# A change to a kernel

A Trainium2 kernel in Tile. Each change is traced through the code before it is run; then its result is given, and at the end why.

## The inputs

From the reference program:

~~~python
D_MODEL = 1024
BATCH = 1
SEQ = 1024
DEPTH = 2
DEC_BATCH = 1
DEC_SEQ = 32
PAST_LEN = 512
CHUNK = 64
Q_BLOCK = 128
N_MIXERS = 2
N_SSD = (DEPTH + 1) // 2
N_SB = DEPTH // 2
SSD_EXPAND = 2
D_INNER = SSD_EXPAND * D_MODEL
SSD_HEADDIM = 64
SSD_HEADS = D_INNER // SSD_HEADDIM
SSD_GROUPS = 8
SSD_HPG = SSD_HEADS // SSD_GROUPS
SSD_STATE = 128
SSD_CONV = 4
CONV_DIM = D_INNER + 2 * SSD_GROUPS * SSD_STATE
D_IN_PROJ = 2 * D_INNER + 2 * SSD_GROUPS * SSD_STATE + SSD_HEADS
SB_HEADS = 16
SB_HEADDIM = D_MODEL // SB_HEADS
SB_SCALE = 1.0 / math.sqrt(SB_HEADDIM)
D_FF = 4 * D_MODEL
EPS = 1e-6
kernel_name = 'hybrid_ssd_stickbreaking_stream_step'
_first_inputs = setup_inputs
_narrow_inputs = setup_inputs
~~~

The reference program's inputs, by name, type and shape:

~~~text
x_prompt: float32 [1, 1024, 1024]
x_sample: float32 [1, 32, 1024]
state_ssm: float32 [1, 1, 32, 64, 128]
state_conv: float32 [1, 1, 3, 4096]
cache_k: float32 [1, 1, 512, 16, 64]
cache_v: float32 [1, 1, 512, 16, 64]
norm_mix: float32 [2, 1024]
norm_mlp: float32 [2, 1024]
ssd_in_w: float32 [1, 1024, 6176]
ssd_conv_w: float32 [1, 4, 4096]
ssd_conv_b: float32 [1, 4096]
ssd_dt_bias: float32 [1, 32]
ssd_a_log: float32 [1, 32]
ssd_d: float32 [1, 32]
ssd_norm_w: float32 [1, 2048]
ssd_out_w: float32 [1, 2048, 1024]
sb_qkv_w: float32 [1, 1024, 3072]
sb_q_gain: float32 [1, 64]
sb_k_gain: float32 [1, 64]
sb_out_w: float32 [1, 1024, 1024]
mlp_up: float32 [2, 1024, 4096]
mlp_down: float32 [2, 4096, 1024]
~~~

## The kernel

This version passes the check below. Parts that the changes do not touch are left out, as marked.

~~~python
from contextlib import ExitStack
import concourse.bass as bass
import concourse.tile as tile
from concourse import mybir
from concourse._compat import with_exitstack
F32 = mybir.dt.float32
F32R = mybir.dt.float32r
BF16 = mybir.dt.bfloat16
AF = mybir.ActivationFunctionType
ALU = mybir.AluOpType
PSUM = bass.MemoryType.PSUM
D = 1024
SEQ = 1024
DEC = 32
T = SEQ + DEC
KD = D // 128
NG = 3
GW = T // NG
GRP = [slice(g * GW, (g + 1) * GW) for g in range(NG)]
# ... lines 20 to 25 left out
C_NMIX = 512
C_NMLP = C_NMIX + 16
# ... lines 28 to 33 left out
C_NW = C_DS + 16
C_QG = C_NW + 16
C_KG = C_QG + 1
C_HALF = C_KG + 1
NC_COLS = C_HALF + 4
def weave(main, side, lead=0):
    n, m = len(main), len(side)
    j = 0
    for i, f in enumerate(main):
        f()
        want = max(i + 1 - lead, 0) * m // (n - lead)
        while j < want:
            side[j]()
            j += 1
    while j < m:
        side[j]()
        j += 1
def late(make, n):
    box = []
    def go(i):
        if i == 0:
            box.extend(make())
            assert len(box) == n, len(box)
        box[i]()
    return [lambda i=i: go(i) for i in range(n)]
@with_exitstack
def hybrid_step(ctx: ExitStack, tc: tile.TileContext, xt, cst, cbf, w_in, w_out, w_up0, w_dn0, w_qkv, w_o,
                w_up1, w_dn1, ssm0, ck, cv, y_o, pssm_o, sssm_o, conv_o, pk_o, v_o):
    nc = tc.nc
    ve, sc, gp, te = nc.vector, nc.scalar, nc.gpsimd, nc.tensor
    dma = nc.sync.dma_start
    cp = ctx.enter_context(tc.tile_pool(name="cp", bufs=1))
    ap = ctx.enter_context(tc.tile_pool(name="ap", bufs=1))
    wp = ctx.enter_context(tc.tile_pool(name="wp", bufs=1))
    hx = ctx.enter_context(tc.tile_pool(name="hx", bufs=1))
    dp = ctx.enter_context(tc.tile_pool(name="dp", bufs=1, space=bass.MemoryType.DRAM))
    cs = cp.tile([128, NC_COLS], F32, name="cs", tag="cs")
    cb16 = cp.tile([128, 320], BF16, name="cb16", tag="cb16")
    ident = cs[:, C_ID:C_ID + 128]
    ones = cs[:, C_ONES:C_ONES + 128]
    blk = cs[:, C_BLK:C_BLK + 128]
    def col(c, n=1):
        return cs[:, c:c + n]
    rstd = ap.tile([128, T], F32, name="rstd", tag="rstd")
    xg = {}
    rota = {"ws": [0, 1], "wh": [0, 1, 2], "wl": [0, 1, 2]}
    def wtile(kind, dt, name):
        n = rota[kind].pop(0)
# ... lines 82 to 92 stand in the diff
        ve.tensor_tensor(lo, st, hi.bitcast(F32), op=ALU.subtract)
        return hi, lo
    def gemm(src, xs, pp, evac, name, f0=0, w=None, tag="g", gmajor=False, mid=None, step=4):
        box = {}
        nk = len(xs)
        def start():
            box["w"] = w() if callable(w) else load_w(src, name)
            box["ps"] = [pp.tile([128, 512], F32, name=f"ps_{name}_{g}", tag=tag) for g in range(NG)]
        def kstep(k):
            if k == 0:
                start()
            wh, wl = box["w"]
            xh, xl = xs[k]
            c = k * (1024 // nk) + f0
            for i, (a, b) in enumerate(((wh, xh), (wh, xl), (wl, xh))):
                for g in range(NG):
                    te.matmul(box["ps"][g][:, :GW], a[:, c:c + 128], b[:, GRP[g]],
                              start=(k == 0 and i == 0), stop=(k == nk - 1 and i == 2))
            if k == nk - 1:
                if mid:
                    mid()
                for g in range(NG):
                    evac(g, box["ps"][g][:, :GW])
        def gstep(g, k0):
            if k0 == 0:
                if g == 0:
                    box["w"] = w() if callable(w) else load_w(src, name)
                box["ps"] = pp.tile([128, 512], F32, name=f"ps_{name}_{g}", tag=tag)
            wh, wl = box["w"]
            for k in range(k0, min(k0 + step, nk)):
                xh, xl = xs[k]
                c = k * (1024 // nk) + f0
                for i, (a, b) in enumerate(((wh, xh), (wh, xl), (wl, xh))):
                    te.matmul(box["ps"][:, :GW], a[:, c:c + 128], b[:, GRP[g]],
                              start=(k == 0 and i == 0), stop=(k == nk - 1 and i == 2))
            if k0 + step >= nk:
                evac(g, box["ps"][:, :GW])
        if gmajor:
            return [lambda g=g, k=k: gstep(g, k) for g in range(NG) for k in range(0, nk, step)]
        return [lambda k=k: kstep(k) for k in range(nk)]
    def run(thunks):
        for f in thunks:
            f()
    def xsplit(d, x, gain, name):
        h = ap.tile([128, T], F32R, name=f"xh_{name}", tag=f"xh{d}")
        l = ap.tile([128, T], F32R, name=f"xl_{name}", tag=f"xl{d}")
        if gain is None:
            sc.activation(h, x, AF.Copy)
            ve.tensor_tensor(l, x, h.bitcast(F32), op=ALU.subtract)
        else:
            sc.activation(h, x, AF.Copy, scale=gain)
            ve.scalar_tensor_tensor(l, x, gain, h.bitcast(F32), op0=ALU.mult, op1=ALU.subtract)
        xg[d] = (h, l)
    def newton(pss, n, out, m):
        for g, ps in enumerate(pss):
            ve.tensor_scalar(m[:, GRP[g]], ps[:, :GW], 1.0 / n, EPS, op0=ALU.mult, op1=ALU.add)
        rsqrt((m, out))
    def rsqrt(*pairs):
        for m, out in pairs:
            sc.activation(out, m, AF.Ln)
        for m, out in pairs:
            sc.activation(out, out, AF.Exp, scale=-0.5)
        for m, out in pairs:
            ve.scalar_tensor_tensor(m, m, -0.5, out, op0=ALU.mult, op1=ALU.mult)
            ve.tensor_tensor(m, m, out, op=ALU.mult)
            ve.scalar_tensor_tensor(out, m, 1.5, out, op0=ALU.add, op1=ALU.mult)
    def colsum(pp, tag, lhs, x, name):
        out = []
        for g in range(NG):
            ps = pp.tile([128, 512], F32, name=f"ss_{name}{g}", tag=tag)
            te.matmul(ps[:, :GW], lhs, x[:, GRP[g]], start=True, stop=True)
            out.append(ps)
        return out
    class Norm:
# ... lines 167 to 169 left out
        def scratch(self, name):
            return self.tp.tile([128, T], F32, name=f"{name}_{self.name}", tag=self.tag, bufs=self.bufs)
        def add(self, d, x, sq=None, add=None):
            xsplit(d, x, col(self.gain + d), f"{self.name}{d}")
# ... lines 174 to 178 left out
            else:
                sc.activation(s, x, AF.Square)
            if self.n:
                (add or (ve if self.n == KD - 1 else gp)).tensor_tensor(self.acc, self.acc, s, op=ALU.add)
            self.n += 1
        def finish(self, pp, tag="g"):
            newton(colsum(pp, tag, ones, self.acc, self.name), D, rstd, self.acc)
    def ssd_layer():
# ... lines 187 to 189 left out
        st = ExitStack()
        with st:
            sp = st.enter_context(tc.tile_pool(name="sp", bufs=1))
            qp = st.enter_context(tc.tile_pool(name="qp", bufs=2))
            first = ExitStack()
            pg = first.enter_context(tc.tile_pool(name="p0", bufs=6, space=PSUM))
            p1 = first.enter_context(tc.tile_pool(name="p1", bufs=2, space=PSUM))
# ... lines 197 to 200 left out
            w48 = load_w(w_in[48], "i48")
            nm = Norm(C_NMIX, qp, "n0", tag="cv")
            for d in range(KD):
                x = hx.tile([128, T], F32, name=f"x0_{d}", tag=f"h{d}")
                dma(x, xt[d])
                if d == 0:
                    dma(cs, cst)
                nm.add(d, x, gp if d % 2 else sc, ve)
            dma(cb16, cbf)
            SW = 288
# ... lines 211 to 214 left out
            def P32(n):
                return qp.tile([128, SW], F32, name=n, tag=n, bufs=1)
            v, dt, u, s, s2, q, acs, rs = (P32(n) for n in ("dtv", "dt", "dtu", "dts", "dts2", "dtq", "acs", "rs"))
            ve.memset(v[:, 256:SW], 0.0)
            def dt_evac(g, ps):
                t0, t1 = g * GW, (g + 1) * GW
                for sg in range(5):
                    lo, hi = max(256 * sg, t0), min(256 * sg + 256, t1, T)
                    if lo < hi:
                        p0, c0 = (32 * sg, lo - 256 * sg) if sg < 4 else (0, lo - 768)
                        ve.tensor_tensor(v[p0:p0 + 32, c0:c0 + hi - lo], ps[96:128, lo - t0:hi - t0],
                                         rstd[96:128, lo:hi], op=ALU.mult)
            def dt_chain():
                na = qp.tile([128, 1], F32, name="na", tag="na", bufs=1)
                sc.activation(na, col(C_AL), AF.Exp)
                sc.activation(v, v, AF.Identity, bias=col(C_DTB))
                sc.activation(u, v, AF.Abs)
                sc.activation(u, u, AF.Exp, scale=-1.0)
                ve.tensor_scalar(s, u, 2.0, None, op0=ALU.add)
                ve.reciprocal(s, s)
                ve.tensor_tensor(s, s, u, op=ALU.mult)
                sc.activation(s2, s, AF.Square)
                ve.tensor_scalar(q, s2, 2.0 / 17, 2.0 / 15, op0=ALU.mult, op1=ALU.add)
                for c in (13, 11, 9, 7, 5, 3, 1):
                    ve.tensor_tensor(q, q, s2, op=ALU.mult)
                    ve.tensor_scalar(q, q, 2.0 / c, None, op0=ALU.add)
                ve.tensor_tensor(q, q, s, op=ALU.mult)
                ve.scalar_tensor_tensor(dt, v, 0.0, q, op0=ALU.max, op1=ALU.add)
                ve.tensor_scalar(u, dt, na[:, 0:1], -1.0, op0=ALU.mult, op1=ALU.mult)
                gp.memset(rs, 1.0)
                for c in range(3):
                    gp.memset(rs[:, 128 * c:128 * c + 1], 0.0)
# ... lines 247 to 277 left out
            def conv_tile(g, kind):
# ... lines 279 to 283 left out
                def evac(gi, ps):
# ... lines 285 to 309 left out
            def z_tile(g, j):
                fi = 6 * g + 4 + j
                box = {}
                def slot():
                    if g == 7:
                        return hx.tile([128, T], F32, name=f"z_{g}{j}", tag=f"h{j}")
                    return qp.tile([128, T], F32, name=f"z_{g}{j}", tag=f"z{j}", bufs=1)
                def evac(gi, ps):
# ... lines 318 to 321 left out
                    if gi == NG - 1:
                        t = qp.tile([128, T + 6], F32, name=f"zt_{g}{j}", tag="cv", bufs=2)
                        sc.activation(t[:, :T], z, AF.Tanh)
                        ve.scalar_tensor_tensor(z, t[:, :T], 1.0, z, op0=ALU.add, op1=ALU.mult)
                        slots[g, f"z{j}"] = z
                return gemm(w_in[fi], [xg[k] for k in range(KD)], pg, evac, f"i{fi}", gmajor=True)
            def scan_thunks(g):
                out = []
                box = {}
                def stage_a(c):
                    w = 128 if c < 8 else 32
                    tk = slice(128 * c, 128 * c + w)
                    B, C, x0, x1 = (slots[g, k] for k in ("B", "C", "x0", "x1"))
                    ab = qp.tile([128, 4, 128], F32, name=f"ab_{g}_{c}", tag="ab", bufs=3)
                    dma(ab[:, :, :w], acs_d[4 * g:4 * g + 4, tk].partition_broadcast(128))
                    A = pa.tile([128, 512], F32, name=f"pa_{g}_{c}", tag="pa", bufs=2)
# ... lines 338 to 341 left out
                    cbm = qp.tile([128, 128], F32, name=f"cbm_{g}_{c}", tag="cbm")
                    ve.tensor_tensor(cbm[0:w, :w], A[0:w, 0:w], cs[0:w, C_MASK:C_MASK + w], op=ALU.mult)
                    L = qp.tile([128, 4, 128], F32, name=f"L_{g}_{c}", tag="L")
                    for h in range(4):
                        ve.tensor_scalar(L[0:w, h, :w], ab[0:w, h, :w], naT[0:w, c, 4 * g + h:4 * g + h + 1], 0.0,
                                         op0=ALU.add, op1=ALU.min)
                    sc.activation(L[0:w, :, :w], L[0:w, :, :w], AF.Exp)
                    ve.tensor_tensor(L[0:w, :, :w], L[0:w, :, :w], cbm[0:w, None, :w].to_broadcast([w, 4, w]), op=ALU.mult)
                    xd = qp.tile([128, 2, 256], F32, name=f"xd_{g}_{c}", tag="xd")
                    xv = A[0:w, 128:384].rearrange("p (h d) -> p h d", d=64)
                    for i, src in enumerate((dtT, ddT)):
                        ve.tensor_tensor(xd[0:w, i, :].rearrange("p (h d) -> p h d", d=64), xv,
                                         src[0:w, c, 4 * g:4 * g + 4, None].to_broadcast([w, 4, 64]), op=ALU.mult)
                    bt = qp.tile([128, 128], F32, name=f"bt_{g}_{c}", tag="bt")
                    sc.activation(bt[0:w, :], A[0:w, 384:512], AF.Copy)
# ... lines 357 to 361 left out
                def stage_b(c):
                    w = 128 if c < 8 else 32
                    tk = slice(128 * c, 128 * c + w)
                    L, xd, bt, ce = box.pop(c)
                    if c == 8:
                        h = qp.tile([128, 256], F32, name=f"h0_{g}", tag="hst", bufs=3)
                        dma(h, ssm0[g])
# ... lines 369 to 372 left out
                    Bp = pa.tile([128, 512], F32, name=f"pb_{g}_{c}", tag="pb", bufs=2)
                    te.matmul(Bp[:, 256:512], bt[0:w, :], xd[0:w, 1, :], start=True, stop=True)
                    for hd in range(4):
                        o = Bp[64 * (hd % 2):64 * (hd % 2) + 64, 128 * (hd // 2):128 * (hd // 2) + w]
                        te.matmul(o, xd[0:w, 0, 64 * hd:64 * hd + 64], L[0:w, hd, :w], start=True, stop=(h is None))
                        if h is not None:
                            te.matmul(o, h[:, 64 * hd:64 * hd + 64], ce[:, hd, :w], start=False, stop=True)
                    hn = qp.tile([128, 256], F32, name=f"h_{g}_{c}", tag="hst", bufs=3)
                    if h is None:
                        ve.tensor_copy(hn, Bp[:, 256:512])
                    else:
                        ht = qp.tile([128, 256], F32, name=f"ht_{g}_{c}", tag="ht", bufs=1)
                        gp.tensor_tensor(ht.rearrange("p (h d) -> p h d", d=64), h.rearrange("p (h d) -> p h d", d=64),
                                         een[:, 4 * g:4 * g + 4, c, None].to_broadcast([128, 4, 64]), op=ALU.mult)
                        ve.tensor_tensor(hn, ht, Bp[:, 256:512], op=ALU.add)
                    for j in range(2):
                        x = slots[g, f"x{j}"]
                        ve.scalar_tensor_tensor(x[:, tk], x[:, tk], col(C_DS + 2 * g + j), Bp[:, 128 * j:128 * j + w],
                                                op0=ALU.mult, op1=ALU.add)
                    box["h"] = hn
                    if c == 7:
                        dma(pssm_o[g], hn)
                    if c == 8:
                        dma(sssm_o[g], hn)
                for c in range(9):
                    out.append(lambda c=c: stage_a(c))
                    if c > 0:
                        out.append(lambda c=c: stage_b(c - 1))
                out.append(lambda: stage_b(8))
                return out
            def gate(g):
                ys = [slots[g, f"x{j}"] for j in range(2)]
                box = {}
                def scratch(n):
                    return qp.tile([128, T + 6], F32, name=f"{n}_{g}", tag="cv", bufs=2)[:, :T]
                def a():
                    box["s"] = [scratch(f"gs{j}") for j in range(2)]
                    for j in range(2):
                        gp.tensor_tensor(ys[j], ys[j], slots[g, f"z{j}"], op=ALU.mult)
                        sc.activation(box["s"][j], ys[j], AF.Square)
                    gp.tensor_tensor(box["s"][0], box["s"][0], box["s"][1], op=ALU.add)
                def b():
                    newton(colsum(pa, "pb", ones, box["s"][0], f"g{g}"), 256, box["s"][1], box["s"][0])
                def c():
                    for j in range(2):
                        ve.scalar_tensor_tensor(ys[j], ys[j], col(C_NW + 2 * g + j), box["s"][1],
                                                op0=ALU.mult, op1=ALU.mult)
                        dma(yn_d[2 * g + j], ys[j])
                return [a, b, c]
            run(gemm(None, [xg[k] for k in range(KD)], pg, dt_evac, "dt", w=lambda: w48, mid=lambda: nm.finish(p1)))
            run(conv_tile(0, "B"))
            run(conv_tile(0, "C"))
            dt_chain()
            run(conv_tile(0, "x0"))
            run(conv_tile(0, "x1"))
            dt_tokens()
            first.close()
            pg = st.enter_context(tc.tile_pool(name="pg", bufs=4, space=PSUM, reuse_waits="tile"))
            pa = st.enter_context(tc.tile_pool(name="pa", bufs=2, space=PSUM, reuse_waits="tile"))
# ... lines 432 to 443 left out
            dma(conv_o, cvo)
            gt = gate(7)
            gt[0]()
            X = load_x(xt, (2, 3, 4, 5, 0, 1, 6, 7))
            main = []
            for b in range(2):
                main += late(lambda b=b: down_block(w_out[b], load_o(yn_d, b, sp, lambda i: f"pre{i % 2}", 1), X, pg,
                                                    f"o{b}", gmajor=True), 24)
            run(main[:5] + gt[1:2] + main[5:10] + gt[2:] + main[10:])
        return yn_d, X
    def mlp_pools(st, stp, name):
        mp = st.enter_context(tc.tile_pool(name=f"mp{name}", bufs=2, reuse_waits="tile"))
        pp = stp.enter_context(tc.tile_pool(name=f"pp{name}", bufs=8, space=PSUM, reuse_waits="tile"))
        return mp, pp
    def accum(X, d, name, scaled=None, add=None):
        def f(g, ps):
            if scaled:
                v = scaled.tile([128, GW], F32, name=f"sx_{name}{d}{g}", tag="v", bufs=3)
                ve.tensor_tensor(v, ps, rstd[:, GRP[g]], op=ALU.mult)
                add.tensor_tensor(X[d][:, GRP[g]], X[d][:, GRP[g]], v, op=ALU.add)
# ... lines 464 to 475 stand in the diff
                d = 2 * dpair + j
                out += gemm(None, xs, pp, accum(X, d, name, scaled, add), f"{name}_{d}", f0=128 * j,
                            w=lambda dpair=dpair, j=j: weights(dpair, j), gmajor=gmajor, step=step)
                if done:
                    out.append(lambda d=d: done(d))
        return out
    def mlp(X, nm, w_up, w_dn, mp, pp, name, done):
        mids = {}
        def up(f):
            def evac(g, ps):
                if g == 0:
                    mids[f] = (mp.tile([128, T], F32R, name=f"mh_{name}{f}", tag="mh", bufs=6),
                               mp.tile([128, T], F32R, name=f"ml_{name}{f}", tag="ml", bufs=6))
                h, l = mids[f]
                v = mp.tile([128, GW], F32, name=f"v_{name}{f}{g}", tag="v", bufs=3)
                sc.activation(v, ps, AF.Relu)
                sc.activation(h[:, GRP[g]], v, AF.Square)
                gp.tensor_tensor(v, v, v, op=ALU.mult)
                ve.tensor_tensor(l[:, GRP[g]], v, h[:, GRP[g]].bitcast(F32), op=ALU.subtract)
            run(gemm(w_up[f], [xg[k] for k in range(KD)], pp, evac, f"u{name}{f}"))
        for f in range(6):
            up(f)
            if f == 1:
                nm.finish(pp)
                sc.activation(rstd, rstd, AF.Square)
        for b in range(8):
            run(down_block(w_dn[b], [mids[4 * b + i] for i in range(4)], X, pp, f"d{name}{b}",
                           done if b == 7 else None, scaled=mp, add=gp if b < 7 else ve))
            for f in range(4 * b + 6, min(4 * b + 10, 32)):
                up(f)
    def attention(o_d, x_d, aa, pp, close_pp, k0):
        at = aa.enter_context(tc.tile_pool(name="at", bufs=1, reuse_waits="tile"))
        pools = {}
        xs = [xg[k] for k in range(KD)]
        data = {}
# ... lines 511 to 516 stand in the diff
        def operand(hp, n, name):
            pool, tag = places[n + 6 * (hp % 2)]
            return pool.tile([128, SEQ], F32R, name=name, tag=tag)
        def project(hp, j, first=False):
            box = {"r": k0}
            nm = f"{'kqv'[j]}{hp}"
            def stat_tile(shape, name):
                return (pools["w"].tile(shape, F32, name=name, tag="w") if pools else
                        pp.tile(shape, F32, name=name, tag="g"))
            def evac(g, ps):
                if j == 1:
                    q_evac(g, ps)
                else:
                    if g == 0:
                        box["r"] = at.tile([128, T], F32, name=f"raw_{nm}", tag="raw", bufs=2)
                    ve.tensor_tensor(box["r"][:, GRP[g]], ps, rstd[:, GRP[g]], op=ALU.mult)
# ... lines 533 to 542 stand in the diff
                    data[hp, j] = [tuple(operand(hp, n + hd, f"q_{nm}{hd}{n}") for n in (2, 4)) for hd in range(2)]
                    qs = at.tile([128, 2 * DEC], F32, name=f"qs_{hp}", tag="qs", bufs=2)
                    gp.memset(qs, 0.0)
                    data[hp, "qs"] = qs
                sc.activation(box["sq"][:, GRP[g]], ps, AF.Square)
                n = min(GW, SEQ - g * GW)
                t = slice(g * GW, g * GW + n)
                for hd, (h, l) in enumerate(data[hp, j]):
                    a, b = (slice(64 * i, 64 * i + 64) for i in (hd, 1 - hd))
                    sc.activation(h[a, t], ps[a, :n], AF.Copy)
                    ve.tensor_tensor(l[a, t], ps[a, :n], h[a, t].bitcast(F32), op=ALU.subtract)
                    if g == NG - 1:
                        ve.tensor_scalar(data[hp, "qs"][a, DEC * hd:DEC * hd + DEC], ps[a, n:], col(C_QG)[a], None,
                                         op0=ALU.mult)
                        dma(h[b].bitcast(F32), h[a].bitcast(F32))
                        dma(l[b].bitcast(F32), l[a].bitcast(F32))
            def vparts():
                r = box["r"]
                V = at.tile([128, 9, 128], F32, name=f"V_{hp}", tag="V", bufs=2)
                data[hp, "V"] = V
                def tr(c0, n):
                    ps = stat_tile([128, 4, 128], f"vt_{hp}{c0}")
                    w = 32 if c0 == 8 else 128
                    for c in range(c0, c0 + n):
                        te.transpose(ps[0:w, c - c0, :], r[:, 128 * c:128 * c + w], ident)
# ... lines 568 to 574 stand in the diff
                gp.memset(m, 1.0)
                def stat():
                    ps = stat_tile([128, 512], f"ss_{nm}")
                    for c in range(8):
                        te.matmul(ps[:, 2 * c:2 * c + 2], box["sq"][:, 128 * c:128 * c + 128], blk[:, 0:128:64],
                                  start=True, stop=True)
                    for hd in range(2):
                        te.matmul(ps[32 * hd:32 * hd + 32, 16:17], box["sq"][:, SEQ:], blk[:, 64 * hd:64 * hd + 1],
# ... lines 583 to 595 stand in the diff
                rs = at.tile([128, T], F32, name=f"rs_{nm}", tag="rs", bufs=1)
                def stat(g):
# ... lines 598 to 631 stand in the diff
            return b
        class Unit:
            def __init__(self, hp, i, h):
                self.hp, self.i, self.h = hp, i, h
                self.cost = 0.375 * (i + 1) + 0.1
                self.pieces = [(c0, min(4, i + 1 - c0)) for c0 in range(0, i + 1, 4)]
                self.ps, self.wt = {}, {}
            def scores(self):
                hp, i, h = self.hp, self.i, self.h
                k, (qh, ql) = data[hp, 0][h], data[hp, 1][h]
                W = 128 * (i + 1)
                nz = 1 if W <= 512 else 2
                n = W // nz
                qb = slice(128 * i, 128 * i + 128)
                zs = []
                for pc in range(nz):
                    z = pools["z"].tile([128, 512], F32, name=f"z_{hp}{i}{h}{pc}", tag="z")
                    nn = max(n, 256)
                    kc = slice(pc * n, pc * n + nn)
# ... lines 651 to 654 left out
                    zs.append((z, n))
                self.b = stick(zs, W, 128, f"{hp}{i}{h}", data[hp, "scale"][:, :, 2 * i + h:2 * i + h + 1])
            def transposes(self, c0, n):
                nm = f"{self.hp}{self.i}{self.h}{c0}"
                ps = pools["w"].tile([128, 4, 128], F32, name=f"wt_{nm}", tag="w")
                for c in range(n):
                    te.transpose(ps[:, c, :], self.b[:, 128 * (c0 + c):128 * (c0 + c) + 128], ident)
                wt = at.tile([128, 4, 128], F32, name=f"wts_{nm}", tag="wt", bufs=4)
                if c0 == 0:
                    sc.activation(wt[:, :n, :], ps[:, :n, :], AF.Copy)
# ... lines 665 to 667 left out
            def products(self, c0, n):
                hp, i, h = self.hp, self.i, self.h
                V = data[hp, "V"]
                if h == 0 and c0 == 0:
                    data[hp, "o"] = pools["o"].tile([128, 512], F32, name=f"o_{hp}{i}", tag="o")
                o = data[hp, "o"]
# ... lines 674 to 676 left out
                if h == 1 and c0 + n == i + 1:
                    O = at.tile([128, 128], F32, name=f"O_{hp}{i}", tag="O", bufs=2)
                    sc.activation(O, o[:, :128], AF.Copy)
                    dma(o_d[hp, :, 128 * i:128 * i + 128], O)
        class Sample:
            cost = 4.0
# ... lines 683 to 685 left out
            def scores(self):
                hp = self.hp
                k = at.tile([128, PAST], F32, name=f"ck_{hp}", tag="ck", bufs=1)
                dma(k, ck[hp])
                self.cv = at.tile([128, 4, 128], F32, name=f"cv_{hp}", tag="cvs", bufs=1)
                dma(self.cv, cv[hp])
                z0 = pools["z"].tile([128, 512], F32, name=f"zs_{hp}", tag="z")
                z1 = pools["z"].tile([128, 512], F32, name=f"zt_{hp}", tag="z")
                qs = data[hp, "qs"]
                te.matmul(z0[0:64, :PAST], qs, k, start=True, stop=True)
                te.matmul(z1[0:64, :DEC], qs, data[hp, "ks"], start=True, stop=False)
                te.matmul(z1[0:64, :DEC], cb16[:, 0:64], cb16[:, 256:288], start=False, stop=True)
                self.b = stick([(z0, PAST), (z1, DEC)], PAST + DEC, 64, f"s{hp}",
                               data[hp, "scale"][:, :, 16:17])
            def transposes(self, c0, n):
                hp = self.hp
                ps = pools["w"].tile([128, 8, 64], F32, name=f"wt_s{hp}", tag="w")
                for c in range(5):
                    w = 128 if c < 4 else DEC
                    te.transpose(ps[0:w, c, :], self.b[0:64, 128 * c:128 * c + w], ident[0:64, 0:64])
                self.wt = at.tile([128, 5, 64], F32, name=f"wts_s{hp}", tag="wt", bufs=4)
                sc.activation(self.wt[:, 0:4, :], ps[:, 0:4, :], AF.Copy)
                sc.activation(self.wt[0:DEC, 4, :], ps[0:DEC, 4, :], AF.Copy)
            def products(self, c0, n):
                hp, wt = self.hp, self.wt
                o = pools["o"].tile([128, 512], F32, name=f"o_s{hp}", tag="o")
                for c in range(4):
                    te.matmul(o[:, :64], self.cv[:, c, :], wt[:, c, :], start=(c == 0), stop=False)
                te.matmul(o[:, :64], data[hp, "V"][0:DEC, 8, :], wt[0:DEC, 4, :], start=False, stop=True)
                O = at.tile([128, DEC], F32, name=f"Os_{hp}", tag="Os", bufs=2)
                for h in range(2):
# ... lines 717 to 726 stand in the diff
            for hd in range(2):
                te.matmul(ps[32 * hd:32 * hd + 32, 16:17], rstd[0:1, SEQ:], ones[0:1, 0:1], start=True, stop=True)
            em = at.tile([128, 17], F32, name="em", tag="em")
            gp.memset(em, 1.0)
            for r, c in ((128, slice(0, 16)), (64, slice(16, 17))):
# ... lines 732 to 756 stand in the diff
        prev = None
        def out(u):
            while (u.hp, "ready") not in data:
# ... lines 760 to 802 stand in the diff
    def load_x(src, order):
        X = [hx.tile([128, T], F32, name=f"X_{src.tensor.name}{d}", tag=f"h{order[d]}") for d in range(KD)]
        for d in range(KD):
            dma(X[d], src[d])
        return X
    def load_o(src, b, tp, tag, bufs=2, mids=False):
        xs = []
        for i in range(4):
            y = tp.tile([128, T], F32, name=f"yl_{tp.name}{b}{i}", tag=tag(i) if callable(tag) else tag, bufs=bufs)
            dma(y, src[4 * b + i])
            if mids:
                xs.append((tp.tile([128, T], F32R, name=f"yh_{tp.name}{b}{i}", tag="mh", bufs=6),
                           tp.tile([128, T], F32R, name=f"yo_{tp.name}{b}{i}", tag="ml", bufs=6)))
                sc.activation(xs[i][0], y, AF.Copy)
                ve.tensor_tensor(xs[i][1], y, xs[i][0].bitcast(F32), op=ALU.subtract)
            else:
                xsplit(4 * (b % 2) + i, y, None, f"y{b}{i}")
                xs.append(xg[4 * (b % 2) + i])
        return xs
    yn_d, X = ssd_layer()
    x_d = dp.tile([KD, 128, T], F32, name="x_d", tag="x_d")
    o_d = dp.tile([KD, 128, T], F32, name="o_d", tag="o_d")
    stp = ExitStack()
    with ExitStack() as st:
        mp, pp = mlp_pools(st, stp, "a")
        nm = Norm(C_NMLP, mp, "n1")
        nm2 = Norm(C_NMIX + 8, mp, "n2")
        for b in range(2, 4):
            run(down_block(w_out[b], load_o(yn_d, b, mp, "sq", mids=b == 3), X, pp, f"o{b}",
                           (lambda d: nm.add(d, X[d])) if b == 3 else None))
        def done(d):
            dma(x_d[d], X[d])
            nm2.add(d, X[d])
        mlp(X, nm, w_up0, w_dn0, mp, pp, "a", done)
        k0 = hx.tile([128, T], F32, name="raw_k0", tag="h6")
        run(gemm(w_qkv[0], [xg[k] for k in range(KD)], pp,
                 lambda g, ps: ve.tensor_tensor(k0[:, GRP[g]], ps, rstd[:, GRP[g]], op=ALU.mult), "k0",
                 mid=lambda: nm2.finish(pp)))
    with ExitStack() as st:
        X = attention(o_d, x_d, st, pp, stp.close, k0)
    with ExitStack() as st:
        mp, pp = mlp_pools(st, st, "b")
        nm = Norm(C_NMLP + 8, mp, "n3")
        run(down_block(w_o[1], load_o(o_d, 1, mp, "sq", mids=True), X, pp, "p1", lambda d: nm.add(d, X[d])))
        mlp(X, nm, w_up1, w_dn1, mp, pp, "b", lambda d: dma(y_o[d], X[d]))
def _layout(i):
# ... lines 849 to 858 left out
    a["xt"] = np.ascontiguousarray(x.T).reshape(KD, 128, T)
# ... lines 860 to 874 left out
    c[:, C_QG] = np.tile(i["sb_q_gain"][0], 2)
    c[:, C_KG] = np.tile(i["sb_k_gain"][0], 2)
# ... lines 877 to 884 left out
    for g in range(8):
        for s in (4096 + 128 * g, 5120 + 128 * g, 2048 + 256 * g, 2176 + 256 * g, 256 * g, 256 * g + 128):
            f.append(w[:, s:s + 128])
    f.append(w[:, 6048:6176])
# ... lines 889 to 891 left out
    a["w_qkv"] = tiles(qkv, 8, 128)[0]
    a["w_o"] = tiles(i["sb_out_w"][0], 4, 256)
# ... lines 894 to 900 left out
_INS = ["xt", "cst", "cbf", "w_in", "w_out", "w_up0", "w_dn0", "w_qkv", "w_o", "w_up1", "w_dn1", "ssm0", "ck", "cv"]
_OUTS = {"y": (KD, 128, T), "pssm": (8, 128, 256), "sssm": (8, 128, 256), "conv": (128, 32, 6),
         "pk": (8, 128, T), "v": (8, 128, T)}
def kernel(**inputs):
# ... lines 905 to 910 left out
    for n in _INS:
        arrays[f"in_{n}"] = lay[n]
        args.append(nc.dram_tensor(f"in_{n}", lay[n].shape, mybir.dt.from_np(lay[n].dtype), kind="ExternalInput").ap())
    for n, s in _OUTS.items():
        args.append(nc.dram_tensor(f"out_{n}", s, F32, kind="ExternalOutput").ap())
# ... lines 916 to 919 left out
def _unlay(o):
# ... lines 921 to 926 left out
    ps, ss = (c(o[n].transpose(0, 2, 1)).reshape(1, 1, 32, 64, 128) for n in ("pssm", "sssm"))
    heads = (1, 1, -1, 16, 64)
    return (c(y[None, :SEQ]), c(y[None, SEQ:]), ps, c(conv[None, None, 0:3]),
            c(k[:SEQ]).reshape(heads), c(v[:SEQ]).reshape(heads), ss, c(conv[None, None, 3:6]),
            c(k[SEQ:]).reshape(heads), c(v[SEQ:]).reshape(heads))
~~~

## The check

Each version is built for the chip and then run in the instruction-level simulator with its race detector on. The run must end, and the outputs must be finite and agree with the reference within bounds. A version can fail by a data race, a semaphore race, a deadlock, NaN or inf, wrong values, a read of memory that it has not written, or a refusal by the build. The simulator fills memory that was never written with NaN and refuses most reads of bytes that still belong to an earlier tile. Tile gives a tile its slot at its first write; tiles of one tag take their slots in the order in which the code first writes them, while other ready work may be reordered; a deadlock over slots is found when the kernel is built.

## Change 1, to the kernel above

~~~diff
--- before.py
+++ after.py
@@ -82,11 +82,10 @@
         rota[kind].append(n)
         return wp.tile([128, 1024], dt, name=f"{kind}_{name}", tag=f"{kind}{n}")
     def load_w(src, name):
-        if isinstance(src, bass.AP):
-            st = wtile("ws", F32, name)
-            dma(st, src)
-        else:
-            st = src
+        st = wtile("ws", F32, name)
+        dma(st, src)
+        return split_w(st, name)
+    def split_w(st, name):
         hi = wtile("wh", F32R, name)
         lo = wtile("wl", F32R, name)
         sc.activation(hi, st, AF.Copy)
@@ -464,12 +463,12 @@
             else:
                 ve.tensor_tensor(X[d][:, GRP[g]], X[d][:, GRP[g]], ps, op=ALU.add)
         return f
-    def down_block(src, xs, X, pp, name, done=None, gmajor=False, step=4, scaled=None, add=None):
+    def down_block(src, xs, X, pp, name, done=None, gmajor=False, step=4, scaled=None, add=None, take=None):
         out = []
         box = {}
         def weights(dpair, j):
             if j == 0:
-                box["w"] = load_w(src[dpair], f"{name}_{dpair}")
+                box["w"] = take() if take else load_w(src[dpair], f"{name}_{dpair}")
             return box["w"]
         for dpair in range(4):
             for j in range(2):
@@ -511,6 +510,26 @@
         extras = []
         done = [0]
         spare = [(kind, rota[kind].pop()) for kind in ("wh", "wl", "ws")]
+        todo = [(w_qkv[3 * hp + j], f"{hp}{j}") for hp, j in
+                [(0, 1), (0, 2), (1, 0)] + [t for hp in range(1, 8) for t in ((hp, 1), (hp, 2), (hp + 1, 0))][:-1]]
+        todo += [(w_o[0, i], f"p{i}") for i in range(4)]
+        staged, ready = [], []
+        def fetch():
+            if todo:
+                src, name = todo.pop(0)
+                st = wtile("ws", F32, name)
+                dma(st, src)
+                staged.append((st, name))
+        def split():
+            if staged:
+                ready.append(split_w(*staged.pop(0)))
+                fetch()
+        def later(n, *fs):
+            extras.extend((done[0] + n, f) for f in fs)
+            extras.sort(key=lambda e: e[0])
+        def take(n=10):
+            later(n, split)
+            return ready.pop(0)
         h = [(hx, f"h{i}") for i in range(8)]
         w = [(wp, f"{kind}{i}") for kind, i in spare]
         places = h[:5] + w[:1] + h[5:] + w[1:] + [(at, "qx")]
@@ -533,10 +552,10 @@
                 if g == NG - 1:
                     parts = (kparts, qparts, vparts)[j]()
                     if first:
-                        data[hp, j, "parts"] = parts
+                        data[hp, j, "parts"] = [f for _, f in parts]
                     else:
-                        parts[0]()
-                        extras.extend((done[0] + 3, f) for f in parts[1:])
+                        for n, f in parts:
+                            later(n, f)
             def q_evac(g, ps):
                 if g == 0:
                     box["sq"] = at.tile([128, T], F32, name=f"sq_{nm}", tag="sqq", bufs=1)
@@ -568,7 +587,7 @@
                     sc.activation(V[0:w, c0:c0 + n, :], ps[0:w, :n, :], AF.Copy)
                     if c0 == 8:
                         data[hp, "ready"] = True
-                return [lambda: dma(v_o[hp], r), lambda: tr(0, 4), lambda: tr(4, 4), lambda: tr(8, 1)]
+                return [(0, lambda: dma(v_o[hp], r)), (2, lambda: tr(0, 4)), (3, lambda: tr(4, 4)), (4, lambda: tr(8, 1))]
             def qparts():
                 m, t = (at.tile([128, 17], F32, name=f"{n}_{nm}", tag=n, bufs=2) for n in ("qm", "qt"))
                 sn = at.tile([128, 2, 17], F32, name=f"qn_{nm}", tag="qn", bufs=2)
@@ -583,13 +602,12 @@
                                   start=True, stop=True)
                     for r, c in ((128, slice(0, 16)), (64, slice(16, 17))):
                         ve.scalar_tensor_tensor(m[0:r, c], ps[0:r, c], 1.0 / 64, em[0:r, c], op0=ALU.mult, op1=ALU.add)
-                    km, krs = data[hp, 0, "rms"]
-                    rsqrt((m, t), (km, krs))
+                def norm():
+                    rsqrt((m, t), data[hp, 0, "rms"])
                     for i, f in enumerate((-0.125, 0.125)):
                         ve.tensor_scalar(sn[:, i, :], t, f, None, op0=ALU.mult)
                     data[hp, "scale"] = sn
-                    data[hp, 0, "rest"]()
-                return [stat]
+                return [(2, stat), (3, norm)] + [(11 + i, f) for i, f in enumerate(data[hp, 0, "rest"])]
             def kparts():
                 r = box["r"]
                 m = at.tile([128, T], F32, name=f"sq_{nm}", tag="sq", bufs=1)
@@ -598,34 +616,35 @@
                     ps = stat_tile([128, 512], f"ss_{nm}{g}")
                     te.matmul(ps[:, :GW], blk, m[:, GRP[g]], start=True, stop=True)
                     ve.tensor_scalar(m[:, GRP[g]], ps[:, :GW], 1.0 / 64, EPS, op0=ALU.mult, op1=ALU.add)
-                def rest():
-                    ve.scalar_tensor_tensor(r, r, col(C_KG), rs, op0=ALU.mult, op1=ALU.mult)
-                    data[hp, 0] = []
-                    for hd in range(2):
-                        a, b = (slice(64 * i, 64 * i + 64) for i in (hd, 1 - hd))
-                        h = operand(hp, hd, f"k_{nm}{hd}")
-                        sc.activation(h[a], r[a, :SEQ], AF.Copy, scale=col(C_QG)[a])
-                        ve.scalar_tensor_tensor(h[b], r[a, :SEQ], col(C_QG)[a], h[a].bitcast(F32),
-                                                op0=ALU.mult, op1=ALU.subtract)
-                        data[hp, 0].append(h)
-                    dma(pk_o[hp], r)
-                    ks = at.tile([128, DEC], F32, name=f"ks_{hp}", tag="ks", bufs=2)
-                    ve.tensor_copy(ks, r[:, SEQ:])
-                    data[hp, "ks"] = ks
+                def rest(hd):
+                    if hd == 0:
+                        ve.scalar_tensor_tensor(r, r, col(C_KG), rs, op0=ALU.mult, op1=ALU.mult)
+                        dma(pk_o[hp], r)
+                        ks = at.tile([128, DEC], F32, name=f"ks_{hp}", tag="ks", bufs=2)
+                        ve.tensor_copy(ks, r[:, SEQ:])
+                        data[hp, "ks"] = ks
+                        data[hp, 0] = []
+                    a, b = (slice(64 * i, 64 * i + 64) for i in (hd, 1 - hd))
+                    h = operand(hp, hd, f"k_{nm}{hd}")
+                    sc.activation(h[a], r[a, :SEQ], AF.Copy, scale=col(C_QG)[a])
+                    ve.scalar_tensor_tensor(h[b], r[a, :SEQ], col(C_QG)[a], h[a].bitcast(F32),
+                                            op0=ALU.mult, op1=ALU.subtract)
+                    data[hp, 0].append(h)
                 data[hp, 0, "rms"] = (m, rs)
-                data[hp, 0, "rest"] = rest
-                return [lambda: sc.activation(m, r, AF.Square)] + [lambda g=g: stat(g) for g in range(NG)]
+                data[hp, 0, "rest"] = [lambda: rest(0), lambda: rest(1)]
+                return [(1, lambda: sc.activation(m, r, AF.Square))] + [(3 + g, lambda g=g: stat(g)) for g in range(NG)]
             if hp == j == 0:
-                return kparts()
-            return gemm(w_qkv[3 * hp + j], xs, pp if first else pools["g"], evac, nm, gmajor=not first, step=1)
+                return [f for _, f in kparts()]
+            return gemm(None, xs, pp if first else pools["g"], evac, nm, w=(lambda: ready.pop(0)) if first else take,
+                        gmajor=not first, step=1)
         def stick(z, W, np_, nm, sn):
             p = at.tile([128, SEQ], F32, name=f"p_{nm}", tag="p", bufs=2)
             b = at.tile([128, SEQ], F32, name=f"b_{nm}", tag="b", bufs=3)
-            c = 0
-            for ps, w in z:
-                sc.activation(p[0:np_, c:c + w], ps[0:np_, :w], AF.Sigmoid, scale=sn[0:np_, 0])
-                sc.activation(b[0:np_, c:c + w], ps[0:np_, :w], AF.Sigmoid, scale=sn[0:np_, 1])
-                c += w
+            for t, f in ((p, 0), (b, 1)):
+                c = 0
+                for ps, w in z:
+                    sc.activation(t[0:np_, c:c + w], ps[0:np_, :w], AF.Sigmoid, scale=sn[0:np_, f])
+                    c += w
             ve.tensor_tensor_scan(p[0:np_, 1:W][:, ::-1], p[0:np_, 1:W][:, ::-1], p[0:np_, 1:W][:, ::-1], 1.0,
                                   op0=ALU.mult, op1=ALU.bypass)
             gp.tensor_tensor(b[0:np_, 0:W - 1], b[0:np_, 0:W - 1], p[0:np_, 1:W], op=ALU.mult)
@@ -717,10 +736,13 @@
                     r = slice(64 * h, 64 * h + 64)
                     sc.activation(O[r], o[r, DEC * h:DEC * h + DEC], AF.Copy)
                 dma(o_d[hp, :, SEQ:], O)
-        with tc.manual_schedule(engines={mybir.EngineType.PE}):
+        fetch()
+        split()
+        with tc.manual_schedule(engines={mybir.EngineType.PE, mybir.EngineType.Activation}):
             kp = project(0, 0, True)
             run(project(0, 1, True))
             kp[0]()
+            split()
             ps = pp.tile([128, 512], F32, name="ps_em", tag="g")
             for c in range(8):
                 te.matmul(ps[:, 2 * c:2 * c + 2], rstd[0:1, 128 * c:128 * c + 128], ones[0:1, 0:2], start=True, stop=True)
@@ -732,25 +754,30 @@
                 sc.activation(em[0:r, c], ps[0:r, c], AF.Square, scale=EPS ** -0.5)
             ve.reciprocal(em, em)
             gv = project(0, 2, True)
-            run(gv[:1] + kp[1:] + data[0, 1, "parts"] + gv[1:])
-            run(project(1, 0, True))
+            qp = data[0, 1, "parts"]
+            run(gv[:1] + kp[1:] + qp[:2] + [split] + gv[1:])
+            run(qp[2:])
+            run(project(1, 0, True) + [split])
             close_pp()
             for n, b in (("g", 2), ("z", 3), ("w", 2), ("o", 1)):
                 pools[n] = aa.enter_context(tc.tile_pool(name=f"at{n}", bufs=b, space=PSUM, reuse_waits="tile"))
-        extras += [(3, f) for f in data[1, 0, "parts"]]
+        for n, f in enumerate(data[1, 0, "parts"]):
+            later(3 + n, f)
         units = []
         for hp in range(8):
             units += [Sample(hp)] + [Unit(hp, i, h) for i in range(8) for h in range(2)]
         per = len(units) // 8
         STEP = 0.447
         X = []
-        def fill(steps, n):
-            for _ in range(min(n, len(steps))):
-                while extras and extras[0][0] <= done[0]:
+        steps = []
+        for hp in range(1, 8):
+            for h, j in ((hp, 1), (hp, 2), (hp + 1, 0)):
+                if h < 8:
+                    steps += late(lambda h=h, j=j: project(h, j), NG * KD)
+        def fill(n):
+            for _ in range(n):
+                if extras and extras[0][0] <= done[0]:
                     extras.pop(0)[1]()
-                    if steps:
-                        steps.pop(0)()
-                        done[0] += 1
                 if steps:
                     steps.pop(0)()
                     done[0] += 1
@@ -760,43 +787,43 @@
                 extras.pop(0)[1]()
             for pc in u.pieces:
                 u.products(*pc)
-        with tc.manual_schedule(engines={mybir.EngineType.PE}):
+        with tc.manual_schedule(engines={mybir.EngineType.PE, mybir.EngineType.Activation}):
             units[0].scores()
             units[1].scores()
-            run(data[0, 2, "parts"][:3])
-            extras.insert(0, (2, data[0, 2, "parts"][3]))
+            first = data[0, 2, "parts"]
+            run(first[:3])
+            later(2, first[3])
             for hp in range(8):
                 mine = units[per * hp:per * hp + per]
                 if hp < 7:
-                    steps = project(hp + 1, 1) + project(hp + 1, 2) + (project(hp + 2, 0) if hp < 6 else [])
+                    share = round(len(steps) / (7 - hp))
                 else:
                     X += load_x(x_d, range(8))
-                    steps = down_block(w_o[0], load_o(o_d, 0, at, "raw", 2), X, pools["g"], "p0", gmajor=True, step=1)
-                later = steps[48:] if hp == 7 else []
-                steps = steps[:48] if hp == 7 else steps
-                all_steps, given, spent = len(steps), 0, 0.0
-                total = sum(u.cost for u in mine) + STEP * all_steps
+                    steps += down_block(None, load_o(o_d, 0, at, "raw", 2), X, pools["g"], "p0", gmajor=True, step=1,
+                                        take=lambda: take(20))
+                    share = 60
+                given, spent = 0, 0.0
+                total = sum(u.cost for u in mine) + STEP * share
                 for n, u in enumerate(mine):
                     if per * hp + n + 2 < len(units):
                         units[per * hp + n + 2].scores()
                     spent += u.cost
                     want = round((total * (n + 1) / per - spent) / STEP)
-                    k = max(0, min(want, all_steps) - given)
+                    k = max(0, min(want, share) - given)
+                    if n == per - 1:
+                        k = share - given
                     given += k
-                    fill(steps, k // 2)
+                    fill(k // 2)
                     for pc in u.pieces:
                         u.transposes(*pc)
-                    fill(steps, k - k // 2)
+                    fill(k - k // 2)
                     if prev:
                         out(prev)
                     prev = u
-                if hp == 7:
-                    fill(steps, 4)
-                    out(prev)
-                steps += later
-                fill(steps, len(steps))
-            for _, f in extras:
-                f()
+            fill(4)
+            out(prev)
+            while steps or extras:
+                fill(1)
         for kind, n in spare:
             rota[kind].append(n)
         return X
~~~

### Trace

1. The diff, hunk by hunk.
 - `load_w` always stages a `ws` tile; new `split_w` writes `wh`/`wl`.
 - `down_block` gains `take`.
 - `todo`, `staged`, `ready`, `fetch`, `split`, `later` and `take` are new.
 - `evac` queues parts with delays; `vparts`, `qparts` and `kparts` return (delay, f) pairs; `rest` is cut in two by `hd`.
 - `stick` writes all of `p`, then all of `b`.
 - The manual order now also covers Activation.
 - `steps` is one list over all heads; `fill` runs at most one extra per step; `share` replaces per-head lists; the tail is `while steps or extras`.

2. Does `todo` name the weights in the order they are consumed? It holds (0,1),(0,2),(1,0), then per hp (hp,1),(hp,2),(hp+1,0). The slice `[:-1]` binds to the comprehension and drops (8,0); then come four `w_o[0, i]`. The steps run (1,1),(1,2),(2,0)...(7,1),(7,2), then dpair 0..3. Prologue: `fetch();split()` gives ready=[01], staged=(0,2). `project(0,1,True)` pops 01. The next `split` gives [02], popped at `gv[:1]`. The split after `qp[:2]` gives [10]; the one after `project(1,0,True)` gives [11]. The orders agree.

3. Is there room in the weight slots? `spare` removes one of each, leaving ws 1, wh 2, wl 2. `split` runs `split_w` before `fetch`, so the next `ws` DMA waits only for reads already emitted. Step 0 takes 11 and queues a split at 10, writing 12 into the slot of (1,0), whose matmuls are earlier on PE. In the down block, take at step 480 and split at 500 put p1 in the slot of (7,2), finished at 479. The split at 524 reuses p0's slot, last read at 503. No ACT instruction waits on a later matmul.

4. Can `ready` be empty at a take? The split is due at +10 with the next take at +24 (+20 against +24 for `w_o`). A projection adds about five extras per 24 steps, one is run per step, and the sort is stable. The backlog is one or two, so it is not empty.

5. Shares. There are 20 projections × 24 = 480 steps. Rounds: 480/7→69, 411/6=68.5→68, 343/5→69, 274/4→68, 206/3→69, 137/2→68, then 69. Head hp+1's q occupies steps 72hp..72hp+23, so `rest` is due at 72hp+34 and +35. For hp=0 the head starts at 0 and needs 35. For hp=6 it starts at 411 and needs 467. Unit costs total 32.6, total = 32.6+30.84 = 63.44. After n=14, spent is 26.4 and want = (55.98−26.4)/0.447 ≈ 66, so done = 477 before `Sample(7).scores()` at n=15. `ks`, `scale` and both k operands exist by then.

6. Could `load_x` claim h5..h7 before head 7's operands do, putting them in the wrong order? `rest` of head 7 runs near done 467, inside hp=6; `q_evac` writes its h7 operand even earlier. `load_x` follows at hp=7. X[0..4] wait for head 6's scores; X[5..7] wait for head 7's. The share of 60 steps is 5 d × 12, so d=5 starts only after every scores call. Its evacuation waits on nothing still to come on PE.

7. In the other direction, is a head's operand set overwritten early? Head hp+1 shares places with hp−1. Its q is first written at step 72hp+7, while loop hp begins near 68.6hp, so all scores of hp−1 are already issued. `V` (bufs 2) is written from about 72hp+49, after the last hp−1 products at loop hp, n=0. `sq` and `rs` with bufs 1 are read by `norm` and `rest(0)` before the next head's writes.

8. The sharpest question under fixed ACT order: `load_o(o_d, 0, at, "raw", 2)` is emitted at hp=7, while v7's raw tile still has its transposes queued (step 479 is the last step of hp=6, parts due 479, 481, 482, 483). The ACT copies of y0..y3 precede the copies that evacuate those transposes. If y1 had to have v7's slot, it would wait for tr(8,1), which needs a `w` slot freed by a later ACT copy, a cycle. But the other `raw` slot was k7's, whose readers (Square, `rest`, the `pk_o` DMA) are all emitted by about done 468. y0 takes it, and y0 is read only by its own split. Tile gives slots at first write from the free ones, so y1, y2 and y3 follow y0 through that slot. Their xh/xl slots depend on PE steps up to 479, already earlier. No cycle forms.

9. ACT order in the unit loop. Scores need `z` (3), at most two per unit, freed by sigmoids earlier on ACT; writing all of `p` first holds both only until the `b` pass. `b` (3) covers n, n+1, n+2, with n−1 already transposed. `wt` (4) covers two pieces of this unit and two of the previous. `w` (2) tiles are evacuated right after the transposes; the second-piece evacuation is in left-out lines. The single `o` is copied before the next product group. `p` (2) is released by DVE and GpSimd work on earlier ACT output. Nothing points forward.

10. `stick` values: `c` restarts for each of `p` and `b`, and `f` picks −0.125 or 0.125, matching the old pair. `rsqrt((m, t), data[hp,0,"rms"])` passes the same (km, krs). k stats come first: head 1's are due 4..6 and q1's `norm` at 26; in the prologue `kp[1:]` precedes `qp[:2]`. `em` is set before `qp[0]`. The multiply by C_KG is done once, under `hd == 0`.

11. PSUM change of pools: after `close_pp`, the pending stats and transposes call `stat_tile`, which chooses `pools["w"]`. Before it, three gemm tiles, three k stats and one q stat fit in 8 bufs; `ps_em` is read earlier.

12. Does the tail loop end? If `steps` empties with an extra due later than `done`, it would spin. The last take is at 552, so its split is due at 572 and total steps are 576. `staged` is empty, so it is a no-op. v7's extras are due by 483. The loop ends.

13. Names: `later` is now only a function; `h` and `w` are rebound after `places` is built. The removed non-AP branch of `load_w` has no printed caller; `w48` uses `w_in[48]`. Legality is unchanged: the same instructions with the same operands, and no new tag or larger tile.

14. Forecast: no fault follows from the printed lines. The riskiest new access is y1's write into `raw` under the fixed Activation order. It is closed by y0 freeing k7's old slot through `xsplit`, with slots given at first write. The remaining doubt is a slot deadlock there, should the free slot be chosen otherwise.

Verdict before the run: it passes the check (chance of passing: 80 in 100).

### Result

The version passed the check.

## Why change 1 passed

A near version deadlocked:

~~~text
DeadlockException: Deadlock detected!
Tile ws_01_16051 (needed by I-16052, InstDMACopy from kernel.py::87) is waiting for a slot of tag 'ws0' of pool 'wp' (bufs=1); all of that tag's slots are held by ws_01_16049.
Tile qs_2_17409 (needed by I-17410, InstMemset from kernel.py::565) is waiting for a slot of tag 'qs' of pool 'at' (bufs=2); all of that tag's slots are held by qs_0_16143, qs_1_16568.
Tile qm_q2_17526 (needed by I-17529, InstMemset from kernel.py::595) is waiting for a slot of tag 'qm' of pool 'at' (bufs=2); all of that tag's slots are held by qm_q0_16166, qm_q1_16689.
[cut]
~~~

From that version to this one:

~~~diff
--- before.py
+++ after.py
@@ -83,9 +83,8 @@
         return wp.tile([128, 1024], dt, name=f"{kind}_{name}", tag=f"{kind}{n}")
     def load_w(src, name):
-        if isinstance(src, bass.AP):
-            st = wtile("ws", F32, name)
-            dma(st, src)
-        else:
-            st = src
+        st = wtile("ws", F32, name)
+        dma(st, src)
+        return split_w(st, name)
+    def split_w(st, name):
         hi = wtile("wh", F32R, name)
         lo = wtile("wl", F32R, name)
@@ -524,5 +523,5 @@
         def split():
             if staged:
-                ready.append(load_w(*staged.pop(0)))
+                ready.append(split_w(*staged.pop(0)))
                 fetch()
         def later(n, *fs):
~~~

The place most easily broken is the staged weight. `spare` takes one `ws` tag out of `rota`, so inside attention every `wtile("ws", ...)` uses the single remaining tag, which has one buffer. `fetch` fills it and puts `(st, name)` in `staged`. The passing `split` calls `split_w(*staged.pop(0))`, which reads `st` directly into `hi` and `lo` and only then calls `fetch`. The next tile of that tag therefore waits for readers already in the program.

The near version called `load_w` there, and its test was `isinstance(src, bass.AP)`. The message shows two tiles named `ws_01`: `ws_01_16049` holds `ws0`, and `ws_01_16051` wants it for `InstDMACopy` I-16052. Line 87 of that version is the `dma(st, src)` inside the AP branch of `load_w`, so the staged tile passed the AP test, and `load_w` made a second tile and issued `dma(st, src)` from the first. That copy reads the first tile, so the first cannot be released before it, while the copy needs the first tile's slot.

The rule is the message's: a tile waits while all slots of its tag are held. The `qs` and `qm` entries are likely knock-on waits. `split_w` stages nothing, so the cycle is absent, and the passing build bears this out.

On a chip. No chip run of this version is shown, and a pass in the simulator leaves that open.

The trace in hindsight. The forecast was right. Step 3 decided it: one `ws` slot, and `split_w` before `fetch`. It did not raise the sharper risk, a staged tile sent through `load_w` and staged a second time; step 13 only noted that the non-AP branch had no printed caller. One detail of step 13 is false, without effect on the verdict: the loop that builds `steps` rebinds `h`, but no printed line of `attention` itself rebinds `w` after `places`. Recounted: shares 69, 68, 69, 68, 69, 68, 69; unit costs 32.6; 477 steps before the scores of `Sample(7)`; last split due at 572 of 576. The pass settles, for this build, the doubt of steps 8 and 14 about the `raw` slots at `load_o`, and the fixed Activation order of step 9, which partly rested on left-out lines.

To carry over. When a change splits staging from use, check that the later helper cannot take the staged tile for a source and stage it again: with one buffer under that tag, the second tile waits for a slot whose holder only its own copy would release.
